# A change to a kernel

A Trainium2 kernel in raw Bass. Each change is traced through the code before it is run; then its result is given, and at the end why.

## The inputs

From the reference program:

~~~python
D_MODEL = 1024
BATCH = 1
SEQ = 1024
DEPTH = 1
CHUNK = 64
Q_BLOCK = 128
SB_HEAD_DIM = 64
SB_WIDTH = D_MODEL // 2
SB_HEADS = SB_WIDTH // SB_HEAD_DIM
GLA_HEADS = 4
GLA_K_WIDTH = D_MODEL // 4
GLA_V_WIDTH = D_MODEL // 2
GLA_KEY_DIM = GLA_K_WIDTH // GLA_HEADS
GLA_VAL_DIM = GLA_V_WIDTH // GLA_HEADS
GLA_RANK = 16
GLA_GATE_TEMP = 16.0
N_BRANCH = 2
EPS = 1e-6
IN_SPLITS = (SB_WIDTH, SB_WIDTH, SB_WIDTH, SB_WIDTH,
             GLA_K_WIDTH, GLA_K_WIDTH, GLA_V_WIDTH, GLA_V_WIDTH,
             GLA_RANK,
             D_MODEL, D_MODEL)
N_IN = 4 * SB_WIDTH + 2 * GLA_K_WIDTH + 2 * GLA_V_WIDTH + GLA_RANK + N_BRANCH * D_MODEL
kernel_name = "stickbreak_gla_gated_hybrid"
_drawn_inputs = setup_inputs
def setup_inputs(seed: int = 0) -> dict:
    key = jax.random.key(seed)
    ks = jax.random.split(key, 12)
    f32 = jnp.float32
    x = jax.random.normal(ks[0], (BATCH, SEQ, D_MODEL), f32)
    g_pre = 1.0 + 0.02 * jax.random.normal(ks[1], (DEPTH, D_MODEL), f32)
    w_in = jax.random.normal(ks[2], (DEPTH, D_MODEL, N_IN), f32) * D_MODEL ** -0.5
    b_gate = 0.01 * jax.random.normal(ks[3], (DEPTH, N_BRANCH * D_MODEL), f32)
    w_alpha_up = jax.random.normal(ks[4], (DEPTH, GLA_RANK, GLA_K_WIDTH), f32) * GLA_RANK ** -0.5
    b_alpha_up = 0.01 * jax.random.normal(ks[5], (DEPTH, GLA_K_WIDTH), f32)
    g_gla_norm = 1.0 + 0.02 * jax.random.normal(ks[6], (DEPTH, GLA_VAL_DIM), f32)
    w_o_sb = jax.random.normal(ks[7], (DEPTH, SB_WIDTH, D_MODEL), f32) * SB_WIDTH ** -0.5
    w_o_gla = jax.random.normal(ks[8], (DEPTH, GLA_V_WIDTH, D_MODEL), f32) * GLA_V_WIDTH ** -0.5
    w_out = jax.random.normal(ks[9], (DEPTH, D_MODEL, D_MODEL), f32) * D_MODEL ** -0.5
    g_final = 1.0 + 0.02 * jax.random.normal(ks[10], (D_MODEL,), f32)
    return {"x": x, "g_pre": g_pre, "w_in": w_in, "b_gate": b_gate,
            "w_alpha_up": w_alpha_up, "b_alpha_up": b_alpha_up, "g_gla_norm": g_gla_norm,
            "w_o_sb": w_o_sb, "w_o_gla": w_o_gla, "w_out": w_out, "g_final": g_final}
def setup_inputs(seed=0):
    import zlib
    import numpy as np
    out = dict(_drawn_inputs(seed))
    spreads = {}
    factors = {'g_pre': 3.721,
     'b_gate': 28.864,
     'b_alpha_up': 24.25,
     'g_gla_norm': 23.582,
     'g_final': 8.487}
    for name, (base, spread) in spreads.items():
        noise = np.random.default_rng([zlib.crc32(name.encode()), seed]).standard_normal(out[name].shape)
        drawn = base * np.exp(spread * noise) if base else spread * noise
        out[name] = __import__('jax').numpy.asarray(drawn.astype(out[name].dtype))
    for name, factor in factors.items():
        out[name] = (out[name] * factor).astype(out[name].dtype)
    return out
~~~

## The kernel

This version passes the check below. Parts that the changes do not touch are left out, as marked.

~~~python
from contextlib import ExitStack
import concourse.bass as bass
from concourse import mybir
ALU = mybir.AluOpType
ACT = mybir.ActivationFunctionType
F32 = mybir.dt.float32
F32R = mybir.dt.float32r
BF16 = mybir.dt.bfloat16
I32 = mybir.dt.int32
P = 128
HALF = 512
NEG = -1.0e30
EPS = 1e-6
D = 1024
SEQ = 1024
# ... lines 16 to 19 left out
DV = 128
CH = 64
RANK = 16
KT = D // P
# ... lines 24 to 38 left out
STACK_STEPS = (9, 14)
SECOND_STEPS = (1, 3)
# ... lines 41 to 92 left out
NP = 7
# ... lines 94 to 97 left out
OP_STEPS = 9
WHOLE_PAIRS = 1
# ... lines 100 to 117 left out
def stickbreak_gla_hybrid(nc, x, g_pre, w_in, b_gate, w_alpha_up, b_alpha_up, g_gla_norm,
# ... lines 119 to 125 left out
    with ExitStack() as ctx:
# ... lines 127 to 139 left out
        stats = at("stats", 25.75, [P, 64])
# ... lines 141 to 144 left out
        F = 124
# ... lines 146 to 189 left out
        mT = at("mT", F + 40, [P, KT, SEQ])
# ... lines 191 to 214 left out
        OUT_AT = (F + 16, F + 28, 0, 4, F, F + 4, F + 8)
        om_hi = [at(f"om_hi{o}", kb, [P, 4, P], F32R) for o, kb in enumerate(OUT_AT)]
        om_lo = [at(f"om_lo{o}", kb + 2, [P, 4, P], F32R) for o, kb in enumerate(OUT_AT)]
        os3 = at("os3", F + 80, [P, 4, P])
        os2 = at("os2", F + 12, [P, 4, P])
        o_sum = at("o_sum", F + 14, [P, HALF])
        x_res = at("x_res", 8, [P, 4, D])
        g_fin = at("g_fin", F + 72, [P, D])
        junk5 = at("junk5", F + 76, [P, D])
        g_fin_row = at("g_fin_row", F + 76, [1, D])
# ... lines 225 to 298 left out
        m_ready = sem("m_ready")
# ... lines 300 to 312 left out
        m_step = sem("m_step")
# ... lines 314 to 318 left out
        mt_lo = sem("mt_lo")
# ... lines 320 to 327 left out
        os_ready = sem("os_ready")
        om_high = sem("om_high")
        om_low = sem("om_low")
# ... lines 331 to 333 left out
        fin_loaded = sem("fin_loaded")
        fin_bc = sem("fin_bc")
        xr_loaded = [sem("xr_loaded0"), sem("xr_loaded1")]
        o5_ready = sem("o5_ready")
        o5_free = sem("o5_free")
        ss5 = sem("ss5")
        rstd5 = sem("rstd5")
        y_done = sem("y_done")
        tail_step = sem("tail_step")
        tail_out = sem("tail_out")
# ... lines 344 to 359 left out
        def _(sp):
# ... lines 361 to 461 left out
            for v in range(1, NP):
# ... lines 463 to 468 left out
                sp.wait_ge(m_step, 3 * v)
# ... lines 470 to 475 left out
            def load_res(p):
                if p >= 2:
                    sp.wait_ge(stored[p % 2], 32)
                for side in range(2):
                    sp.dma_start(x_res[:, 2 * (p % 2) + side, :], x_rows[2 * p + side]).then_inc(xr_loaded[p % 2], 16)
            def store(p, side, done):
                sp.wait_ge(y_done, done)
                sp.dma_start(out_rows[2 * p + side], x_res[:, 2 * (p % 2) + side, :]).then_inc(stored[p % 2], 16)
            sp.wait_ge(wout_l, 3)
            sp.dma_start(g_fin_row[0:1, :], g_final.rearrange("(a d) -> a d", a=1)).then_inc(fin_loaded, 16)
# ... lines 486 to 489 left out
            sp.wait_ge(m_step, 3 * NP + 5)
# ... lines 491 to 493 left out
            if WHOLE_PAIRS == 2:
                load_res(1)
            for p in range(4):
                if p == WHOLE_PAIRS - 1:
                    sp.wait_ge(o5_ready, 4 * WHOLE_PAIRS - 2)
# ... lines 499 to 501 left out
                for n in range(2):
                    if p < 3 or n == 0:
                        store(p, n if p < WHOLE_PAIRS else 1 - n, 2 * p + n + 1)
                if p < 2:
                    load_res(p + 2)
            sp.wait_ge(tail_out, 1)
            sp.dma_start(out_rows[ST - 2][:, 0:HALF], x_res[:, 2, 0:HALF]).then_inc(stored[1], 16)
            sp.wait_ge(y_done, ST)
            sp.dma_start(out_rows[ST - 2][:, HALF:D], x_res[:, 2, HALF:D]).then_inc(stored[1], 16)
# ... lines 511 to 513 left out
        def _(pool):
# ... lines 515 to 523 left out
            for k in range(4):
# ... lines 525 to 529 left out
                pool.tensor_tensor(ts[:, 0, :], top[:, HALF:D], top[:, 0:HALF], ALU.subtract).then_inc(wsum_done, 1)
                pool.tensor_tensor(ts[:, 2, :], low[:, HALF:D], top[:, HALF:D], ALU.subtract).then_inc(wsum_done, 1)
                pool.wait_ge(wsum_done, 4 * k + 1)
                pool.tensor_tensor(ts[:, 1, :], low[:, HALF:D], ts[:, 0, :], ALU.subtract).then_inc(wsum_done, 1)
                pool.wait_ge(wsum_done, 4 * k + 3)
                pool.tensor_tensor(ts[:, 3, :], low[:, 0:HALF], ts[:, 1, :], ALU.subtract).then_inc(wsum_done, 1)
            pool.wait_ge(g_done, 8 * PAIRS)
            pool.memset(mask8[:, :, :], 1.0).then_inc(const_done, 1)
            pool.memset(reset[:, :], 1.0).then_inc(const_done, 1)
            pool.memset(sT[:, :, :, :], 0.0).then_inc(const_done, 1)
            pool.wait_ge(const_done, 8)
            pool.affine_select(out=mask8[:, :, :], in_=mask8[:, :, :], compare_op=ALU.is_ge, fill=0.0, base=CH,
                               pattern=[[0, ST], [1, CH]], channel_multiplier=-1).then_inc(const_done, 1)
            pool.wait_ge(const_done, 9)
# ... lines 544 to 569 stand in the diff
            pe.wait_ge(vec_loaded, 64)
            pe.transpose(pj[0][:, 0:27], vec_rows[:, :], ident[0:27, 0:27]).then_inc(vec_turned, 1)
            def turn_first(t):
                pe.wait_ge(x_normed, t + 1)
                for k in range(KT - 1):
                    mm = pe.transpose(first7[k][:, P * t:P * t + P], x_t[:, t, P * k:P * k + P], ident[:, :])
                    if t == 3:
# ... lines 577 to 611 left out
            def low_rank(h, k):
                if k == 0:
                    pe.wait_ge(lr_split, 2)
                for part in (h_hi, h_lo):
                    mm = pe.matmul(sc[0:2 * RANK, HALF * h:HALF * h + HALF], w_lr[:, k, :],
                                   part[:, k, HALF * h:HALF * h + HALF],
                                   start=(k == 0 and part is h_hi), stop=(k == KT - 1 and part is h_lo))
# ... lines 619 to 637 left out
            def pair(i):
                plan = plan_projection()
                for step in range(STEPS):
# ... lines 641 to 668 left out
                    if step >= 3 and step % 2:
# ... lines 670 to 674 left out
                        for b in range(blocks):
                            c0 = P * max(0, b - 2 * g)
                            for part in (wt_hi, wt_lo):
                                mm = pe.matmul(ob[gg % 2][:, c0:256], v_st[:, e, b, :], part[g % 2][:, b, c0:256],
                                               start=(b == 0 and part is wt_hi),
# ... lines 680 to 725 left out
            for ev in gla_events():
# ... lines 727 to 764 left out
                elif kind == "kv":
# ... lines 766 to 769 left out
                    for c in range(NCH - 1):
                        row, b = CH * (c % 2), c // 2
# ... lines 772 to 778 left out
                elif kind == "o":
# ... lines 780 to 782 left out
                    for b0 in (0, 4):
# ... lines 784 to 788 left out
                        for b in range(b0, b0 + 4):
                            for e in range(2):
                                own = slice(HD * e, HD * e + HD)
# ... lines 792 to 870 left out
            for c, (t, e) in enumerate(WHOLE_TILES):
                part = 1 - e
# ... lines 873 to 875 left out
                if c >= 4:
                    pe.wait_ge(o5_free, c - 3)
                if t and e:
                    pe.wait_ge(mt_lo, t + 2)
                for u in range(KT):
                    k = KT - 1 - u
                    if t == 0 and u % 2 == 0:
                        pe.wait_ge(wout_l, 4 * part + u // 2 + 1)
                    if c == 0 and k in (0, KT - 1):
                        pe.wait_ge(mt_lo, 1 if k else 2)
                    for p in range(3):
                        mm = pe.matmul(ring4[c % 4], (m_lo if p == 2 else m_hi)[t % 2][:, k, :],
                                       (wout_lo if p == 1 else wout_hi)[part][:, u, :],
                                       start=(u == 0 and p == 0), stop=(u == KT - 1 and p == 2))
                mm.then_inc(o5_ready, 1)
            w11 = (wout_hi[1][:, 0:4, :], wout_lo[1][:, 0:4, :])
            w21 = (wout_hi[1][:, 4:KT, :], wout_lo[1][:, 4:KT, :])
            w22 = (wout_hi[0][:, 4:KT, :], wout_lo[0][:, 4:KT, :])
            wt1, wt2, wt3, wt4 = [(hi[:, :, :], lo[:, :, :]) for hi, lo in tw]
# ... lines 895 to 901 stand in the diff
                    pe.wait_ge(comb, 5 * NP + 1)
                    pe.wait_ge(sig_a, 2 * NP)
                if o == 0 and n == 1:
                    pe.wait_ge(o5_free, 4 * WHOLE_PAIRS)
                if o == 0 and n == 2:
                    pe.wait_ge(pair_step, OP_STEPS)
                if o in READ_BY:
                    pe.wait_ge(pair_step, OP_STEPS * n + READ_BY[o])
                if n == 0 and o in TW_LOW:
                    pe.wait_ge(tw_low, TW_LOW[o])
                pe.wait_ge(om_low, NP * n + o + 1)
                bank_of = gate_banks[n % 2][OUT_BANK[o]]
                for j in range(4):
                    for q in range(3):
                        mm = pe.matmul(bank_of, (om_lo if q == 2 else om_hi)[o][:, 3 - j, :],
# ... lines 917 to 919 left out
            for p in range(WHOLE_PAIRS, 4):
# ... lines 921 to 923 left out
        def _(act):
# ... lines 925 to 929 left out
            act.activation(scratch[:, :], stats[:, 63:64], ACT.Sqrt)
            def row_norms(tiles):
                for t in tiles:
# ... lines 933 to 935 left out
                    act.activation(junk[:, :], x_t[:, t, :], ACT.Square, accum_out=stats[:, t:t + 1])\
                        .then_inc(sq_done, 1)
                    act.wait_ge(sq_done, 2 * t + 1)
                    act.activation(stats[:, 8 + t:9 + t], stats[:, t:t + 1], ACT.Sqrt,
                                   bias=stats[:, 63:64], scale=1.0 / D).then_inc(sq_done, 1)
            def h_high(rounds):
                for r in rounds:
                    g, k = r // KT, r % KT
                    act.wait_ge(tr_ready, r + 1)
                    act.activation(h_hi[:, k, HALF * g:HALF * g + HALF], x_bank(r)[:, :], ACT.Copy,
                                   scale=cols[:, k:k + 1]).then_inc(tr_act, 1)
            def high_part(n, slot, loads, done_sem, done):
# ... lines 948 to 950 left out
                act.activation(w_hi[:, slot, :, :], w_raw[:, slot, :, :], ACT.Copy).then_inc(hi_done, 1)
            def stage(dst, c, h, bank):
                act.wait_ge(proj_ready, c + 1)
                act.activation(dst[:, HALF * h:HALF * h + 256], pj[bank][:, 0:256], ACT.Copy).then_inc(proj_act, 1)
            def stack(e, part):
                own = slice(HD * e, HD * e + HD)
                if part == 0:
                    act.activation(q_st[e][own, :], stage_q[own, :], ACT.Copy).then_inc(stack_hi, 1)
                else:
                    act.activation(k_hi[e][own, :], stage_k[own, :], ACT.Copy).then_inc(stack_hi, 1)
            def stage_whole(dst, c, h):
# ... lines 962 to 964 left out
                act.activation(dst[:, lo:mid], pj[h][:, 0:256], ACT.Copy).then_inc(proj_act, 1)
                act.activation(dst[:, mid:hi], pj[h][:, 256:HALF], ACT.Copy).then_inc(proj_free, 1)
            def lr_quarters(h):
                act.wait_ge(lr_ready, h + 1)
                act.activation(lr_p[64 * h:64 * h + 2 * RANK, :], sc[0:2 * RANK, HALF * h:HALF * h + 256],
                               ACT.Copy).then_inc(lr_out, 1)
# ... lines 971 to 977 left out
            act.activation(w_lr[:, :, 0:RANK], lr_raw[:, :, :], ACT.Copy).then_inc(lr_split, 1)
            row_norms([6])
            act.wait_ge(raw2_loaded, 16)
            act.activation(w2_hi[:, :, :], w2_raw[:, :, :], ACT.Copy).then_inc(hi_done, 1)
# ... lines 982 to 991 left out
            for part in range(2):
                stack(0, part)
# ... lines 994 to 998 left out
            def pair(i, last):
                plan = plan_projection()
                dsts = [None, stage_q, stage_k, v_t]
                act.activation(scratch[:, :], stats[:, 63:64], ACT.Sigmoid)
                for step in range(STEPS):
                    if step < 16:
                        keys = (step % 8 + 1) * P
                        act.wait_ge(scores_ready, 16 * i + step + 1)
                        act.activation(surv[:, step % 2, 0:keys], sc[:, 0:keys], ACT.Sigmoid, scale=-HD ** -0.5)
                        act.activation(beta[:, step % 2, 0:keys], sc[:, 0:keys], ACT.Sigmoid, scale=HD ** -0.5)\
                            .then_inc(sig_done, 1)
                    for n, r in enumerate(ROUNDS):
                        if r[0] == "v" and r[1] == step:
                            act.wait_ge(tr_ready, RPP * i + R0 + n + 1)
                            act.activation(v_st[:, :, 4 * r[2]:4 * r[2] + 4, 0:HD],
                                           tr[n % 2][:, :].rearrange("p (b e d) -> p e b d", d=HD, e=2),
                                           ACT.Copy).then_inc(tr_act, 1)
                    if step in SECOND_STEPS:
                        stack(1, SECOND_STEPS.index(step))
                    if step in STACK_STEPS and not last:
                        part = STACK_STEPS.index(step)
                        act.wait_ge(proj_free, 8 * i + (12 if part else 10))
# ... lines 1021 to 1035 left out
                    if step >= 3 and step % 2:
# ... lines 1037 to 1039 left out
                        act.activation(o_low[HD * e:HD * e + HD, gg % 2, :], ob[gg % 2][HD:P, 0:256],
                                       ACT.Copy).then_inc(o_copied, 1)
# ... lines 1042 to 1083 left out
            def gate_half(g, h):
                act.wait_ge(gate_ready, 2 * g + h + 1)
                act.activation(gate[:, g, HALF * h:HALF * h + HALF], pj[h][:, :], ACT.Sigmoid,
                               bias=cols[:, 8 + 8 * g:9 + 8 * g]).then_inc(gate_free, 1)
            t1, t2 = t12[:, 0, :], t12[:, 1, :]
            for ev in gla_events():
# ... lines 1090 to 1094 left out
                elif kind == "alpha":
                    hp = ev[1]
                    for j in range(4):
                        act.wait_ge(alpha_ready, 4 * hp + j + 1)
                        act.activation(t1[:, 256 * j:256 * j + 256], ring4[j][:, 0:256], ACT.Abs,
                                       bias=cols[:, 24 + hp:25 + hp]).then_inc(alpha_abs, 1)
# ... lines 1101 to 1123 left out
                elif kind == "norm":
                    act.wait_ge(oi_sum, 4 * ev[1] + 4)
                    act.activation(stats[:, 32:48], stats[:, 16:32], ACT.Sqrt, bias=stats[:, 63:64],
                                   scale=1.0 / DV).then_inc(sq_done, 1)
# ... lines 1128 to 1139 left out
            def wout_high(c):
# ... lines 1141 to 1143 left out
                act.activation(wout_hi[e][:, kk:kk + 2, :], wout_raw[c][:, :, :], ACT.Copy).then_inc(wout_h, 1)
            def split_m0(part):
                ks = slice(1, KT) if part == 0 else slice(0, 1)
                act.wait_ge(m_ready, 2)
                act.wait_ge(m_step, 3 * NP if part else 3 * (NP - 1))
                act.wait_ge(prod_done, NP * (NP - 1) + 2)
                act.activation(m_hi[0][:, ks, :], mT[:, ks, 0:P], ACT.Copy).then_inc(mt_hi, 1)
# ... lines 1151 to 1157 left out
            def copy_y(n, b):
                c = 4 * (n - 31) + b
                act.wait_ge(y_ready, c + 5)
                if c == 0:
                    act.wait_ge(m_ready, 2)
                if c >= 2:
                    act.wait_ge(y_stored[c % 2], 16 * (c // 2))
                act.activation(y_ring[:, c % 2, :], ring4[c % 4], ACT.Copy).then_inc(y_copied, 1)
            t1_hi = h_hi[:, 0:4, HALF:SEQ]
            def high_t(q, dst, src):
                act.wait_ge(t_raw, q)
                act.activation(dst, src, ACT.Copy).then_inc(t_hi, 1)
            def high_item(v, j):
# ... lines 1171 to 1180 left out
                act.activation(gw_hi[j][:, :, :], item_src[j], ACT.Copy).then_inc(item_hi, 1)
# ... lines 1182 to 1201 left out
            def finish_b(v):
                act.wait_ge(comb, 5 * v + 5)
                act.activation(gates2[:, 1, 0:HALF], gates2[:, 1, 0:HALF], ACT.Sigmoid,
                               bias=cols[:, 17 + v:18 + v]).then_inc(sig_b, 1)
            def finish_part(part, done):
                ps = slice(256 * part, 256 * part + 256)
                act.wait_ge(comb, done)
                act.activation(gates2[:, 1, ps], gates2[:, 1, ps], ACT.Sigmoid,
                               bias=cols[:, 16 + NP:17 + NP]).then_inc(sig_b, 1)
            for v in range(NP):
# ... lines 1212 to 1218 left out
                if v:
                    act.wait_ge(m_step, 3 * v - 2)
                act.activation(gates2[:, 0, HALF:SEQ], gate_banks[v % 2][0], ACT.Copy).then_inc(p1_copied, 1)
# ... lines 1222 to 1229 left out
                act.activation(gates2[:, 1, HALF:SEQ], gates2[:, 1, HALF:SEQ], ACT.Sigmoid,
                               bias=cols[:, 17 + v:18 + v]).then_inc(sig_b, 1)
# ... lines 1232 to 1234 left out
                act.activation(gates2[:, 0, 0:HALF], gate_banks[v % 2][0], ACT.Sigmoid,
                               bias=cols[:, 9 + v:10 + v]).then_inc(sig_a, 1)
# ... lines 1237 to 1242 left out
                act.activation(gates2[:, 0, HALF:SEQ], gates2[:, 0, HALF:SEQ], ACT.Sigmoid,
                               bias=cols[:, 9 + v:10 + v]).then_inc(sig_a, 1)
                if v + 1 < NP:
                    high_item(v + 1, 5)
            def split_m(t):
# ... lines 1248 to 1250 left out
                else:
                    act.wait_ge(o5_ready, 2 * (t - 2) + 2)
                    act.wait_ge(m_step, 3 * NP + 5)
                act.activation(m_hi[t % 2][:, :, :], mT[:, :, P * t:P * t + P], ACT.Copy).then_inc(mt_hi, 1)
            def out_source(p, o):
                a, b = slice(2 * P * p, 2 * P * p + P), slice(2 * P * p + P, 2 * P * p + 2 * P)
                return (mT[:, 0:4, a], mT[:, 0:4, b], mT[:, 4:KT, a], mT[:, 4:KT, b], os2[:, :, :], os3[:, :, :],
                        mT[:, 0:4, a])[o]
            def high_out(p, o):
                n = p - WHOLE_PAIRS
                if n == 0:
                    if o < 3:
                        act.wait_ge(prod_done, NP * NP)
                        act.wait_ge(m_step, 3 * NP + 5)
                    if o == 3:
                        act.wait_ge(wout_l, 3)
                    if o >= 4:
                        act.wait_ge(o5_ready, 4 * WHOLE_PAIRS - (0 if o == 6 else 1))
                else:
                    act.wait_ge(out_prod, NP * (n - 1) + o + 1)
                if o >= 3:
                    act.wait_ge(os_ready, 4 * n + (2, 3, 1, 4)[o - 3])
                act.activation(om_hi[o][:, :, :], out_source(p, o), ACT.Copy).then_inc(om_high, 1)
            def high_tw(n):
                act.wait_ge(tw_loaded[n], 16)
                for half in range(2):
# ... lines 1277 to 1283 stand in the diff
            def copy_u2(p):
                n = p - WHOLE_PAIRS
                act.wait_ge(out_prod, NP * n + 5)
                act.wait_ge(pair_step, OP_STEPS * n)
                act.activation(o_sum[:, :], gate_banks[n % 2][1], ACT.Copy).then_inc(u2_copied, 1)
            finish_part(0, 5 * NP)
            finish_part(1, 5 * NP + 1)
            split_m0(1)
            split_m(1)
            wout_high(6)
            wout_high(7)
            for o in range(2):
                high_out(1, o)
# ... lines 1297 to 1311 stand in the diff
                row, done = 2 * (p % 2), OP_STEPS * (p - WHOLE_PAIRS)
                for o in range(4):
                    high_out(p + 1, o)
                copy_u2(p)
                for o in range(4, NP - 1):
                    high_out(p + 1, o)
                act.wait_ge(pair_step, done + 8)
                square(2 * p, row + 1)
                high_out(p + 1, NP - 1)
                act.wait_ge(pair_step, done + 9)
# ... lines 1322 to 1342 stand in the diff
            dve.memset(stats[:, 63:64], EPS).then_inc(cols_ready, 1)
            dve.memset(ramp[:, 0, :], 1.0).then_inc(ramp_step, 1)
            dve.memset(ident[:, :], 0.0).then_inc(ident_ready, 1)
            dve.wait_ge(ramp_step, 1)
            dve.tensor_tensor_scan(ramp[:, 1, :], ramp[:, 0, :], ramp[:, 0, :], 0.0, ALU.mult, ALU.add)\
                .then_inc(ramp_step, 1)
            dve.wait_ge(ramp_step, 2)
# ... lines 1350 to 1352 left out
            for q in range(4):
                qs = slice(32 * q, 32 * q + 32)
                dve.tensor_tensor(ident[qs, qs], ramp[qs, 1, qs], ramp[qs, 2, qs], ALU.is_equal)\
                    .then_inc(ident_ready, 1)
            def norm_rows(tiles):
                for t in tiles:
                    dve.wait_ge(sq_done, 2 * t + 2)
                    dve.reciprocal(stats[:, 8 + t:9 + t], stats[:, 8 + t:9 + t]).then_inc(rstd_ready, 1)
                    dve.wait_ge(rstd_ready, t + 1)
                    dve.tensor_scalar(x_t[:, t, :], x_t[:, t, :], stats[:, 8 + t:9 + t], None, ALU.mult)\
                        .then_inc(x_normed, 1)
            def low_part(n, slot):
                dve.wait_ge(hi_done, n + 1)
                dve.tensor_tensor(w_lo[:, slot, :, :], w_raw[:, slot, :, :], w_hi[:, slot, :, :].bitcast(F32),
                                  ALU.subtract).then_inc(lo_done, 1)
            def h_low(rounds):
                for r in rounds:
                    g, k = r // KT, r % KT
                    hs = slice(HALF * g, HALF * g + HALF)
                    dve.wait_ge(tr_act, r + 1)
                    dve.scalar_tensor_tensor(out=h_lo[:, k, hs], in0=x_bank(r)[:, :], scalar=cols[:, k:k + 1],
                                             in1=h_hi[:, k, hs].bitcast(F32), op0=ALU.mult, op1=ALU.subtract)\
# ... lines 1375 to 1378 left out
            def stack(e, part, done):
                own, other = slice(HD * e, HD * e + HD), slice(HD * (1 - e), HD * (1 - e) + HD)
                dve.wait_ge(stack_hi, done + 1)
                if part == 0:
                    dve.tensor_tensor(q_st[e][other, :], stage_q[own, :], q_st[e][own, :].bitcast(F32),
                                      ALU.subtract).then_inc(stack_ready, 1)
                else:
                    dve.tensor_tensor(k_lo[e][own, :], stage_k[own, :], k_hi[e][own, :].bitcast(F32),
                                      ALU.subtract).then_inc(stack_ready, 1)
# ... lines 1388 to 1401 left out
            dve.tensor_tensor(w_lr[:, :, RANK:2 * RANK], lr_raw[:, :, :], w_lr[:, :, 0:RANK].bitcast(F32),
                              ALU.subtract).then_inc(lr_split, 1)
            norm_rows([6])
            dve.wait_ge(hi_done, 3)
            dve.tensor_tensor(w2_lo[:, :, :], w2_raw[:, :, :], w2_hi[:, :, :].bitcast(F32),
                              ALU.subtract).then_inc(lo_done, 1)
# ... lines 1408 to 1417 left out
            for part in range(2):
                stack(0, part, part)
# ... lines 1420 to 1425 left out
            def pair(i, last):
                plan = plan_projection()
                for step in range(STEPS):
                    if step < 16:
# ... lines 1430 to 1432 left out
                        dve.tensor_tensor_scan(s[:, ::-1], s[:, ::-1], s[:, ::-1], 1.0, ALU.mult, ALU.bypass)\
                            .then_inc(scan_done, 1)
                        dve.wait_ge(scan_done, 16 * i + step + 1)
                        dve.tensor_tensor(beta[:, step % 2, 0:keys], beta[:, step % 2, 0:keys],
                                          surv[:, step % 2, 1:keys + 1], ALU.mult).then_inc(w_ready, 1)
                    for n, r in enumerate(ROUNDS):
                        if r[0] == "v" and r[1] == step:
                            dve.wait_ge(tr_act, RPP * i + R0 + n + 1)
                            vb = slice(4 * r[2], 4 * r[2] + 4)
                            dve.tensor_tensor(v_st[:, :, vb, HD:P],
                                              tr[n % 2][:, :].rearrange("p (b e d) -> p e b d", d=HD, e=2),
                                              v_st[:, :, vb, 0:HD].bitcast(F32), ALU.subtract).then_inc(tr_free, 1)
                    if step in SECOND_STEPS:
                        part = SECOND_STEPS.index(step)
                        stack(1, part, 4 * i + 2 + part)
                    if step in STACK_STEPS and not last:
                        part = STACK_STEPS.index(step)
                        stack(0, part, 4 * i + 4 + part)
                    for j, h, k, p in plan[step]:
# ... lines 1452 to 1456 left out
                        if j == 0:
                            dve.wait_ge(proj_act, c + 1)
                            dve.tensor_tensor(z_silu[:, HALF * h:HALF * h + HALF], pj[h][:, :], z_sig[:, :],
                                              ALU.mult).then_inc(proj_free, 1)
                    if step >= 3 and step % 2:
# ... lines 1462 to 1466 left out
                        dve.tensor_tensor(low, ob[gg % 2][0:HD, 0:256], low, ALU.add).then_inc(o_free, 1)
                        dve.wait_ge(o_free, 8 * i + gg + 3)
                        dve.wait_ge(proj_free, 8 * i + 7 + g // 2)
                        dve.tensor_tensor(G[own, bass.ds(i, 1), 256 * g:256 * g + 256].rearrange("p a c -> p (a c)"),
                                          low, z_silu[own, 256 * g:256 * g + 256], ALU.mult).then_inc(g_done, 1)
                    for n, r in enumerate(ROUNDS):
                        if r[0] == "w" and r[1] == step:
# ... lines 1474 to 1477 left out
                            dve.tensor_tensor(wt_lo[g % 2][:, b0:b0 + nb, qs],
                                              tr[n % 2][:, 0:P * nb].rearrange("p (b q) -> p b q", q=P),
                                              wt_hi[g % 2][:, b0:b0 + nb, qs].bitcast(F32),
                                              ALU.subtract).then_inc(tr_free, 1)
# ... lines 1482 to 1645 left out
            def last_operand(k):
# ... lines 1647 to 1654 left out
                dve.tensor_tensor(a, a, b, ALU.add).then_inc(t_raw, 1)
# ... lines 1656 to 1660 left out
            def weight_sums(v):
# ... lines 1662 to 1664 left out
                dve.tensor_tensor(s3t[:, :, :], a11, a21, ALU.subtract).then_inc(s_ready, 1)
                dve.tensor_tensor(a21, a21, a22, ALU.add).then_inc(s_ready, 1)
                dve.wait_ge(s_ready, 4 * v + 2)
                dve.tensor_tensor(s2t[:, :, :], a21, a11, ALU.subtract).then_inc(s_ready, 1)
                dve.wait_ge(s_ready, 4 * v + 3)
                dve.tensor_tensor(s4t[:, :, :], a12, s2t[:, :, :], ALU.subtract).then_inc(s_ready, 1)
# ... lines 1671 to 1674 left out
            def split_m0(part):
                ks = slice(1, KT) if part == 0 else slice(0, 1)
                dve.wait_ge(mt_hi, part + 1)
                dve.tensor_tensor(m_lo[0][:, ks, :], mT[:, ks, 0:P], m_hi[0][:, ks, :].bitcast(F32),
                                  ALU.subtract).then_inc(mt_lo, 1)
            def wout_low(c):
# ... lines 1681 to 1683 left out
                dve.tensor_tensor(wout_lo[e][:, kk:kk + 2, :], wout_raw[c][:, :, :],
                                  wout_hi[e][:, kk:kk + 2, :].bitcast(F32), ALU.subtract).then_inc(wout_l, 1)
# ... lines 1686 to 1703 left out
            def last_block(v):
                dve.wait_ge(prod_done, NP * v + 7)
                dve.tensor_tensor(s_b1, s_b1, gate_banks[v % 2][3], ALU.add).then_inc(comb, 1)
            def merge_b(v):
                own = KT - 2 - v
                dve.wait_ge(sig_b, 2 * v + 2)
                dve.tensor_tensor(s_b, s_b, y_back[:, 1, :], ALU.mult).then_inc(m_step, 1)
                dve.wait_ge(m_step, 3 * v + 2)
                dve.tensor_tensor(mT[:, own, :], mT[:, own, :], s_b, ALU.add).then_inc(m_step, 1)
            for v in range(NP):
                banks = gate_banks[v % 2]
# ... lines 1715 to 1722 left out
                if v:
                    dve.wait_ge(m_step, 3 * v)
                dve.tensor_tensor(s_b1, s_a2, banks[1], ALU.add).then_inc(comb, 1)
# ... lines 1726 to 1731 left out
                dve.tensor_tensor(s_b2, s_b1, banks[2], ALU.add).then_inc(comb, 1)
# ... lines 1733 to 1742 left out
                dve.tensor_tensor(s_b2, s_b2, banks[3], ALU.add).then_inc(comb, 1)
# ... lines 1744 to 1751 left out
                dve.tensor_tensor(s_a2, s_b1, banks[2], ALU.add).then_inc(comb, 1)
                if v + 1 == NP:
                    wout_low(4)
                if v + 1 < NP:
                    dve.wait_ge(sig_a, 2 * v + 2)
                    dve.wait_ge(back_loaded, 32 * v + 32)
                    dve.tensor_tensor(mT[:, KT - 2 - v, :], s_a, y_back[:, 0, :], ALU.mult).then_inc(m_step, 1)
                    low_item(v + 1, 5)
                    last_block(v)
            def split_m(t):
                dve.wait_ge(mt_hi, t + 2)
                dve.tensor_tensor(m_lo[t % 2][:, :, :], mT[:, :, P * t:P * t + P], m_hi[t % 2][:, :, :].bitcast(F32),
                                  ALU.subtract).then_inc(mt_lo, 1)
            def last_part(part):
                ps = slice(256 * part, 256 * part + 256)
                dve.wait_ge(prod_done, NP * NP)
                dve.tensor_tensor(s_b[:, ps], s_b[:, ps], banks[3][:, ps], ALU.add).then_inc(comb, 1)
            def merge_a(ts):
                dve.wait_ge(sig_a, 2 * NP)
                dve.wait_ge(back_loaded, 32 * NP)
                dve.tensor_tensor(mT[:, 0, ts], s_a[:, ts], y_back[:, 0, ts], ALU.mult).then_inc(m_step, 1)
            def merge_part(ts, gates_done, done):
                dve.wait_ge(sig_b, gates_done)
                dve.tensor_tensor(s_b[:, ts], s_b[:, ts], y_back[:, 1, ts], ALU.mult).then_inc(m_step, 1)
                dve.wait_ge(m_step, done)
                dve.tensor_tensor(mT[:, 0, ts], mT[:, 0, ts], s_b[:, ts], ALU.add).then_inc(m_step, 1)
            def row_sum(c):
                t, e = WHOLE_TILES[c]
                es = slice(HALF * e, HALF * e + HALF)
                if t % 2 == 0 and e:
                    dve.wait_ge(xr_loaded[t // 2], 32)
                dve.wait_ge(o5_ready, c + 1)
                dve.tensor_tensor(x_res[:, t, es], ring4[c % 4], x_res[:, t, es], ALU.add).then_inc(o5_free, 1)
            def out_source(p, o):
                a, b = slice(2 * P * p, 2 * P * p + P), slice(2 * P * p + P, 2 * P * p + 2 * P)
                return (mT[:, 0:4, a], mT[:, 0:4, b], mT[:, 4:KT, a], mT[:, 4:KT, b], os2[:, :, :], os3[:, :, :],
# ... lines 1788 to 1794 stand in the diff
                    dve.wait_ge(tw_high, high_done + half + 1)
                    dve.tensor_tensor(tw[n][1][:, hs, :], tw_raw[n][:, hs, :], tw[n][0][:, hs, :].bitcast(F32),
                                      ALU.subtract).then_inc(tw_low, 1)
            def norm_row(n, row):
                dve.wait_ge(ss5, 2 * n + 2)
                if n >= 2:
                    dve.wait_ge(y_done, n - 1)
                dve.reciprocal(stats[:, 52 + n % 2:53 + n % 2], stats[:, 50 + n % 2:51 + n % 2]).then_inc(rstd5, 1)
                dve.wait_ge(rstd5, n + 1)
                dve.scalar_tensor_tensor(out=x_res[:, row, :], in0=x_res[:, row, :],
                                         scalar=stats[:, 52 + n % 2:53 + n % 2], in1=g_fin[:, :],
                                         op0=ALU.mult, op1=ALU.mult).then_inc(y_done, 1)
            first, second, rest = slice(0, 256), slice(256, HALF), slice(HALF, SEQ)
# ... lines 1808 to 1810 left out
            last_part(1)
            merge_part(first, 2 * NP, 3 * NP - 1)
            split_m0(1)
            split_m(1)
            merge_a(slice(256, SEQ))
            merge_part(second, 2 * NP + 1, 3 * NP + 2)
# ... lines 1817 to 1837 stand in the diff
                banks = gate_banks[n % 2]
                lo, hi = slice(0, HALF), slice(HALF, D)
                xa1, xa2, xb1, xb2 = (x_res[:, row, lo], x_res[:, row, hi], x_res[:, row + 1, lo], x_res[:, row + 1, hi])
                def gather(prods, out, in0, in1, op, after):
                    dve.wait_ge(out_prod, NP * n + prods)
                    if after:
                        dve.wait_ge(pair_step, done + after)
                    dve.tensor_tensor(out, in0, in1, op).then_inc(pair_step, 1)
                def next_low(o):
                    if p < 3:
# ... lines 1848 to 1879 stand in the diff
            dve.wait_ge(y_done, 5)
            dve.reciprocal(stats[:, 52:53], stats[:, 50:51]).then_inc(rstd5, 1)
            dve.wait_ge(rstd5, ST - 1)
            dve.scalar_tensor_tensor(out=x_res[:, 3, :], in0=x_res[:, 3, :], scalar=stats[:, 52:53], in1=g_fin[:, :],
                                     op0=ALU.mult, op1=ALU.mult).then_inc(y_done, 1)
            dve.wait_ge(ss5, 17)
            dve.wait_ge(y_done, 6)
            dve.reciprocal(stats[:, 53:54], stats[:, 51:52]).then_inc(rstd5, 1)
            dve.wait_ge(rstd5, ST)
            dve.scalar_tensor_tensor(out=x_res[:, 2, HALF:D], in0=x_res[:, 2, HALF:D], scalar=stats[:, 53:54],
                                     in1=g_fin[:, HALF:D], op0=ALU.mult, op1=ALU.mult).then_inc(y_done, 1)
_INS = ["x", "g_pre", "w_in", "b_gate", "w_alpha_up", "b_alpha_up", "g_gla_norm",
        "w_o_sb", "w_o_gla", "w_out", "g_final"]
def kernel(**inputs):
# ... lines 1894 to 1902 left out
    args.append(nc.dram_tensor("out_y", (1, SEQ, D), F32, kind="ExternalOutput").ap())
# ... lines 1904 to 1906 left out
~~~

## The check

Each version is built for the chip and then run in the instruction-level simulator with its race detector on. The run must end, and the outputs must be finite and agree with the reference within bounds. A version can fail by a data race, a semaphore race, a deadlock, NaN or inf, wrong values, a read of memory that it has not written, or a refusal by the build. The simulator fills memory that was never written with NaN and refuses most reads of bytes that still belong to an earlier tile.

## Change 1, to the kernel above

~~~diff
--- before.py
+++ after.py
@@ -544,26 +544,9 @@
             pool.affine_select(out=mask8[0:CH, :, :], in_=mask8[0:CH, :, :], compare_op=ALU.is_ge, fill=0.0, base=0,
                                pattern=[[0, ST], [1, CH]], channel_multiplier=-1).then_inc(const_done, 1)
             pool.memset(reset[:, 0:SEQ:CH], 0.0).then_inc(const_done, 1)
-            pool.wait_ge(m_ready, 2)
-            pool.wait_ge(m_step, 3 * NP + 5)
-            for p in range(WHOLE_PAIRS, 4):
-                n = p - WHOLE_PAIRS
-                a, b = slice(2 * P * p, 2 * P * p + P), slice(2 * P * p + P, 2 * P * p + 2 * P)
-                o11, o21, o12, o22 = mT[:, 4:KT, a], mT[:, 4:KT, b], mT[:, 0:4, a], mT[:, 0:4, b]
-                if n:
-                    pool.wait_ge(om_low, NP * (n - 1) + 6)
-                pool.tensor_tensor(os3[:, :, :], o11, o21, ALU.subtract).then_inc(os_ready, 1)
-                pool.wait_ge(os_ready, 4 * n + 1)
-                pool.tensor_tensor(o21, o21, o22, ALU.add).then_inc(os_ready, 1)
-                pool.wait_ge(os_ready, 4 * n + 2)
-                if n == 0:
-                    pool.wait_ge(fin_loaded, 16)
-                    pool.partition_broadcast(g_fin[:, :], g_fin_row[0:1, :], P).then_inc(fin_bc, 1)
-                    pool.wait_ge(o5_ready, 4 * WHOLE_PAIRS)
-                pool.tensor_tensor(os2[:, :, :], o21, o11, ALU.subtract).then_inc(os_ready, 1)
-                pool.wait_ge(os_ready, 4 * n + 3)
-                pool.wait_ge(om_low, NP * n + 1)
-                pool.tensor_tensor(o12, o12, os2[:, :, :], ALU.subtract).then_inc(os_ready, 1)
+            pool.wait_ge(fin_loaded, 16)
+            pool.wait_ge(mt_lo, 3)
+            pool.partition_broadcast(g_fin[:, :], g_fin_row[0:1, :], P).then_inc(fin_bc, 1)
         @block.tensor
         def _(pe):
             pe.wait_ge(ident_ready, 5)
@@ -895,7 +878,7 @@
             out_moving = [w21, wt4, w11, wt1, wt2, wt3, w22]
             OUT_BANK = (0, 3, 1, 2, 1, 3, 2)
             READ_BY = {4: 3, 5: 2, 6: 4}
-            TW_LOW = {1: 2, 3: 8, 4: 6, 5: 4}
+            TW_LOW = {1: 2, 3: 6, 4: 4, 5: 8}
             def out_block(p, o):
                 n = p - WHOLE_PAIRS
                 if o == 0 and n == 0:
@@ -1277,7 +1260,10 @@
                     hs = slice(2 * half, 2 * half + 2)
                     act.activation(tw[n][0][:, hs, :], tw_raw[n][:, hs, :], ACT.Copy).then_inc(tw_high, 1)
             def square(n, row):
-                act.activation(junk5[:, :], x_res[:, row, :], ACT.Square, accum_out=stats[:, 48 + n % 2:49 + n % 2])                    .then_inc(ss5, 1)
+                if n >= 2:
+                    act.wait_ge(rstd5, n - 1)
+                act.activation(junk5[:, :], x_res[:, row, :], ACT.Square, accum_out=stats[:, 48 + n % 2:49 + n % 2])\
+                    .then_inc(ss5, 1)
                 act.wait_ge(ss5, 2 * n + 1)
                 act.activation(stats[:, 50 + n % 2:51 + n % 2], stats[:, 48 + n % 2:49 + n % 2], ACT.Sqrt,
                                bias=stats[:, 63:64], scale=1.0 / D).then_inc(ss5, 1)
@@ -1297,15 +1283,15 @@
             high_tw(3)
             for o in range(2, 4):
                 high_out(1, o)
-            high_tw(2)
             high_tw(1)
-            act.wait_ge(fin_bc, 1)
-            act.wait_ge(o5_free, 3)
-            square(0, 0)
             high_tw(0)
             high_out(1, 5)
             high_out(1, 4)
             high_out(1, 6)
+            high_tw(2)
+            act.wait_ge(fin_bc, 1)
+            act.wait_ge(o5_free, 3)
+            square(0, 0)
             act.wait_ge(o5_free, 4)
             square(1, 1)
             for p in range(WHOLE_PAIRS, 3):
@@ -1322,21 +1308,26 @@
                 square(2 * p + 1, row)
             done, ss = OP_STEPS * (3 - WHOLE_PAIRS), 12
             act.wait_ge(pair_step, done + 3)
-            act.activation(junk5[:, 0:HALF], x_res[:, 2, 0:HALF], ACT.Square, accum_out=stats[:, 54:55])                .then_inc(ss5, 1)
+            act.activation(junk5[:, 0:HALF], x_res[:, 2, 0:HALF], ACT.Square, accum_out=stats[:, 54:55])\
+                .then_inc(ss5, 1)
             copy_u2(3)
             act.wait_ge(pair_step, done + 8)
             act.wait_ge(ss5, ss + 1)
             act.activation(junk5[:, :], x_res[:, 3, :], ACT.Square, accum_out=stats[:, 48:49]).then_inc(ss5, 1)
             act.wait_ge(ss5, ss + 2)
-            act.activation(stats[:, 50:51], stats[:, 48:49], ACT.Sqrt, bias=stats[:, 63:64], scale=1.0 / D)                .then_inc(ss5, 1)
+            act.activation(stats[:, 50:51], stats[:, 48:49], ACT.Sqrt, bias=stats[:, 63:64], scale=1.0 / D)\
+                .then_inc(ss5, 1)
             act.wait_ge(pair_step, done + 9)
-            act.activation(junk5[:, HALF:D], x_res[:, 2, HALF:D], ACT.Square, accum_out=stats[:, 55:56])                .then_inc(ss5, 1)
+            act.activation(junk5[:, HALF:D], x_res[:, 2, HALF:D], ACT.Square, accum_out=stats[:, 55:56])\
+                .then_inc(ss5, 1)
             act.wait_ge(tail_step, 1)
             act.wait_ge(ss5, ss + 4)
-            act.activation(stats[:, 51:52], stats[:, 55:56], ACT.Sqrt, bias=stats[:, 56:57], scale=1.0 / D)                .then_inc(ss5, 1)
+            act.activation(stats[:, 51:52], stats[:, 55:56], ACT.Sqrt, bias=stats[:, 56:57], scale=1.0 / D)\
+                .then_inc(ss5, 1)
             act.wait_ge(rstd5, ST)
             act.wait_ge(tail_step, 2)
-            act.activation(x_res[:, 2, 0:HALF], x_res[:, 2, 0:HALF], ACT.Copy, scale=stats[:, 53:54])                .then_inc(tail_out, 1)
+            act.activation(x_res[:, 2, 0:HALF], x_res[:, 2, 0:HALF], ACT.Copy, scale=stats[:, 53:54])\
+                .then_inc(tail_out, 1)
         @block.vector
         def _(dve):
             dve.sem_inc(o_free, 2)
@@ -1788,7 +1779,8 @@
                         mT[:, 0:4, a])[o]
             def low_out(p, o, nth):
                 dve.wait_ge(om_high, NP * (p - WHOLE_PAIRS) + nth + 1)
-                dve.tensor_tensor(om_lo[o][:, :, :], out_source(p, o), om_hi[o][:, :, :].bitcast(F32), ALU.subtract)                    .then_inc(om_low, 1)
+                dve.tensor_tensor(om_lo[o][:, :, :], out_source(p, o), om_hi[o][:, :, :].bitcast(F32), ALU.subtract)\
+                    .then_inc(om_low, 1)
             def low_tw(n, high_done):
                 for half in range(2):
                     hs = slice(2 * half, 2 * half + 2)
@@ -1817,21 +1809,37 @@
             merge_part(rest, 2 * NP + 1, 3 * NP + 4)
             for c in range(5, KT):
                 wout_low(c)
-            row_sum(0)
+            def item_sums(p, part):
+                a, b = slice(2 * P * p, 2 * P * p + P), slice(2 * P * p + P, 2 * P * p + 2 * P)
+                o11, o21, o12, o22 = mT[:, 4:KT, a], mT[:, 4:KT, b], mT[:, 0:4, a], mT[:, 0:4, b]
+                n = p - WHOLE_PAIRS
+                if part == 0:
+                    if n == 0:
+                        dve.wait_ge(m_step, 3 * NP + 5)
+                    else:
+                        dve.wait_ge(om_low, NP * n)
+                    dve.tensor_tensor(os3[:, :, :], o11, o21, ALU.subtract).then_inc(os_ready, 1)
+                    dve.wait_ge(os_ready, 4 * n + 1)
+                    dve.tensor_tensor(o21, o21, o22, ALU.add).then_inc(os_ready, 1)
+                else:
+                    dve.wait_ge(os_ready, 4 * n + 2)
+                    if n == 0:
+                        dve.wait_ge(o5_ready, 4 * WHOLE_PAIRS)
+                    dve.tensor_tensor(os2[:, :, :], o21, o11, ALU.subtract).then_inc(os_ready, 1)
+                    dve.wait_ge(os_ready, 4 * n + 3)
+                    dve.wait_ge(om_low, NP * n + 1)
+                    dve.tensor_tensor(o12, o12, os2[:, :, :], ALU.subtract).then_inc(os_ready, 1)
+            item_sums(1, 0)
             low_out(1, 0, 0)
             low_out(1, 1, 1)
-            row_sum(1)
             low_tw(3, 0)
             low_out(1, 2, 2)
-            row_sum(2)
             low_out(1, 3, 3)
-            low_tw(2, 2)
-            low_tw(1, 4)
-            row_sum(3)
-            low_tw(0, 6)
-            low_out(1, 4, 5)
-            low_out(1, 5, 4)
-            low_out(1, 6, 6)
+            row_sum(0)
+            row_sum(1)
+            low_tw(1, 2)
+            item_sums(1, 1)
+            low_tw(0, 4)
             for p in range(WHOLE_PAIRS, 4):
                 n = p - WHOLE_PAIRS
                 row, done = 2 * (p % 2), OP_STEPS * n
@@ -1848,32 +1856,50 @@
                         low_out(p + 1, o, o)
                 dve.wait_ge(xr_loaded[p % 2], 32 * (p // 2 + 1))
                 gather(1, xa1, banks[0], xa1, ALU.add, 0)
+                if n == 0:
+                    low_out(1, 4, 5)
+                    low_out(1, 5, 4)
                 gather(2, xb2, xb2, banks[3], ALU.subtract, 0)
-                next_low(0)
-                next_low(1)
+                if n == 0:
+                    low_out(1, 6, 6)
+                else:
+                    next_low(0)
+                    next_low(1)
                 gather(3, xa1, banks[1], xa1, ALU.add, 1)
                 if n == 0:
-                    dve.wait_ge(fin_bc, 1)
-                for m in range(2):
-                    if n == 0:
-                        if p == 1 or m:
-                            norm_row(2 * p - 2 + m, 2 * ((p - 1) % 2) + m)
-                    else:
+                    low_tw(2, 6)
+                    gather(4, xb2, banks[2], xb2, ALU.add, 2)
+                    row_sum(2)
+                    row_sum(3)
+                    next_low(0)
+                    next_low(1)
+                    next_low(2)
+                else:
+                    for m in range(2):
                         norm_row(2 * p - 2 + m, 2 * ((p - 1) % 2) + 1 - m)
-                next_low(2)
-                gather(4, xb2, banks[2], xb2, ALU.add, 2)
+                    next_low(2)
+                    gather(4, xb2, banks[2], xb2, ALU.add, 2)
                 if p == 3:
                     dve.wait_ge(ss5, 13)
-                    dve.tensor_scalar(stats[:, 56:57], stats[:, 54:55], 1.0 / D, EPS, ALU.mult, ALU.add)                        .then_inc(tail_step, 1)
+                    dve.tensor_scalar(stats[:, 56:57], stats[:, 54:55], 1.0 / D, EPS, ALU.mult, ALU.add)\
+                        .then_inc(tail_step, 1)
                     dve.tensor_tensor(xa1, xa1, g_fin[:, 0:HALF], ALU.mult).then_inc(tail_step, 1)
+                else:
+                    item_sums(p + 1, 0)
                 next_low(3)
                 dve.wait_ge(u2_copied, n + 1)
                 gather(5, xa2, o_sum[:, :], xa2, ALU.add, 0)
+                if p < 3:
+                    item_sums(p + 1, 1)
                 next_low(4)
                 gather(6, o_sum[:, :], o_sum[:, :], banks[3], ALU.add, 5)
                 gather(6, xb1, xb1, o_sum[:, :], ALU.add, 6)
                 gather(6, xb2, xb2, o_sum[:, :], ALU.add, 6)
                 next_low(5)
+                if n == 0:
+                    dve.wait_ge(fin_bc, 1)
+                    norm_row(0, 0)
+                    norm_row(1, 1)
                 gather(7, xa2, banks[2], xa2, ALU.add, 5)
                 next_low(6)
             dve.wait_ge(ss5, 15)
~~~

### Trace

1. The diff, hunk by hunk.
 - Pool: the os3/os2/o21/o12 sums go. What stays is a `g_fin` broadcast behind `fin_loaded` 16 and the new `mt_lo` 3.
 - PE: `TW_LOW` becomes {1:2, 3:6, 4:4, 5:8}.
 - ACT `square`: gains `rstd5 >= n - 1` for n >= 2.
 - ACT preamble: tw order 3,1,0,2, and `square(0, 0)` moves behind all `high_out(1, ·)`.
 - ACT tail and `low_out`: line joins only.
 - DVE: `item_sums` writes os3, os2, mT and increments os_ready. `row_sum` 2 and 3, `low_tw(2)`, `low_out(1,4..6)` and `norm_row` 0 and 1 move into the first loop trip.

2. Pool `g_fin`, F+72 to F+76 (196 to 200 KiB). The old order was `m_step` 26, the new one is `mt_lo` 3. `mt_lo` reaches 3 at DVE `split_m(1)`, before `merge_a(slice(256, SEQ))` and two `merge_part`s. Can these still read what lies there?
 - They touch mT (164 to 196), the s_a/s_b sums with gates2, and y_back.
 - gates2 and y_back are indexed [P, 2, SEQ], 8 KiB each. Covering 196 to 200 would mean either overlapping mT below 196 or covering 200 to 204 as well.
 - 200 to 204 is `g_fin_row`, which a DMA fills behind only `wout_l` 3, before SP's `m_step` 26. The tight case is the s_a/s_b views, whose declarations are left out, though their names and gate use point to gates2.
 - PE product operands are finished: `last_part` waits `prod_done` 49 before `split_m(1)`. `wout_low(4)` also precedes it, as it preceded `m_step` 26.
 - No overlap shows in the printed lines.

3. Readers of `g_fin` and `g_fin_row`. `norm_row(0, 0)` follows `dve.wait_ge(fin_bc, 1)`. `junk5` shares 200 to 204 with `g_fin_row`, and ACT waits `fin_bc` before `square(0, 0)`. Both close.

4. The tw counts. ACT order 3,1,0,2 gives `tw_high` 2,4,6,8. DVE `low_tw(3, 0)`, `(1, 2)`, `(0, 4)`, `(2, 6)` wait 1-2, 3-4, 5-6, 7-8 and give `tw_low` 2,4,6,8. `out_moving` has wt4 at item 1, wt1 at 3, wt2 at 4, wt3 at 5, so the needs are 2, 6, 4, 8. They match `TW_LOW`.

5. `high_tw(0)` used to follow `o5_free` 3 on ACT and now does not. Could tw[0] lie over weights that the whole tiles still read? `high_tw` waits `tw_loaded[n]`; the DMAs and the addresses are left out. On DVE, `low_tw(0, 4)` follows `item_sums(1, 1)`, which waits `o5_ready` 4, so the low half is covered. The high half rests on `tw_loaded`; this stays a small unseen risk.

6. `item_sums` for n = 0. Part 0 waits `m_step` 26, all of whose printed increments are DVE's own. The lost `m_ready` 2 reaches DVE through ACT `split_m0`, which waits it before incrementing `mt_hi`, which DVE waits. The pair-1 columns 256:512 are not those of `split_m0` or `split_m(1)` (0:256). The o21 overwrite waits `os_ready` 1. Part 1 waits `os_ready` 2 and `o5_ready` 4 before os2, then `os_ready` 3 and `om_low` 1 before o12, so item 0 is already split. All operands are full-height SBUF tensors, legal on VectorE.

7. os_ready readers. ACT items 3,4,5,6 wait 2,3,1,4, which are add, os2, os3, o12. The increments come from one engine with a wait between dependent ones. Item 5 before 4 on ACT makes them `om_high` 5 and 6. `low_out(1, 4, 5)` waits 6, `low_out(1, 5, 4)` waits 5. Low 4 becomes `om_low` 5, low 5 becomes 6, as PE's `om_low >= o + 1` expects.

8. First trip, deadlock question.
 - In the printed lines whole tiles need only `mt_lo` 3 and `wout_l` up to 8, and `wout_low(7)` precedes `item_sums`. So `o5_ready` reaches 4 without any `row_sum`.
 - gather 1 needs item 0. Lows 4 and 5 need ACT highs 5 and 4, which precede the squares. gather 2 needs item 1 (`tw_low` 2). Low 6 needs high 6. gather 3 needs item 2.
 - `low_tw(2, 6)` needs `high_tw(2)`, also before the squares. gather 4 needs item 3 with `tw_low` 6, already given.
 - `row_sum(2)` and `row_sum(3)` then bring `o5_free` to 4, releasing `square(0, 0)` and `square(1, 1)`.
 - `next_low(0..2)` need ACT `high_out(2, 0..2)`, which follow with `out_prod` 1..3. No cycle so far.

9. Rest of that trip. `item_sums(2, 0)` waits `om_low` 7 and gives `os_ready` 6. ACT `high_out(2, 3)` waits `out_prod` 4 and `os_ready` 6, and low 3 follows. `copy_u2(1)` waits `out_prod` 5: item 4 needs `pair_step` 3, met. gather 5, then `item_sums(2, 1)` waits `om_low` 8 and gives `os_ready` 7, 8. Highs 4 and 5 need `out_prod` 5, 6 and `os_ready` 7, 5. Item 5 needs `pair_step` 2 and `tw_low` 8, both met. The three gather-6 steps reach `pair_step` 8, then `norm_row` 0 and 1 have `ss5` 2 and 4.

10. The new `rstd5` wait. `square(2, ·)` waits `pair_step` 8 and `rstd5` 1. DVE's `norm_row(0, 0)` gives that without needing ACT beyond `square(0, 0)`. `square` rewrites stats[50] only after `norm_row(0)`'s reciprocal; `square(3)` waits `rstd5` 2 for stats[51]. ACT then does `high_out(2, 6)` with `out_prod` 7 and `os_ready` 8. gather 7 gives `pair_step` 9.

11. Middle trip, p = 2, n = 1. SP stores pair 0 on `y_done` 1 and 2, then `load_res(2)`, so `xr_loaded[0]` reaches 64. PE item 0 waits `o5_free` 4, already given. Norms 2 and 3 wait `ss5` 6 and 8, produced before ACT's p = 2 highs. `item_sums(3, 0)` waits `om_low` 14, so every pair-2 low has read os3 and os2 before they are rewritten; ACT's highs precede those lows through `om_high`. `high_out(3, 3)` waits `os_ready` 10, given after gather 4. `square(4)` and `square(5)` wait `rstd5` 3 and 4.

12. Last trip, p = 3. No `item_sums`, no `next_low`. Norms 4 and 5 use `ss5` 10 and 12. The tail square half is released at `pair_step` 21 and gives `ss5` 13, which DVE waits. The tail counts (`ss5` 14 to 17, `rstd5` 7 and 8, `y_done` 5 to 8) are as before.

13. PSUM. The delayed `row_sum` 2 and 3 read ring4 while PE fills `gate_banks[0]`. The PSUM page of the Trainium skill says two engines in one bank and quadrant collide. PE waits `o5_free` 4 before n = 1, which fits ring4 being the other gate set, and n = 0 products could already start before the row sums. Items 4, 5, 6 re-enter banks 1, 3, 2 only after `pair_step` 3, 2, 4, the readers of the earlier contents.

14. Weighing. Every printed count closes, with no cycle. The riskiest new access is the early `g_fin` broadcast: `mt_lo` 3 covers the products, and the placement of mT and `g_fin_row` leaves no room for an 8 KiB gate buffer there. The remaining doubt is the placement of tw[0] and of s_a/s_b, a possible data race. The forecast is a pass.

Verdict before the run: it passes the check (chance of passing: 79 in 100).

### Result

The version passed the check. It also gave the right result on a Trainium2 chip.

## Why change 1 passed

A near version deadlocked:

~~~text
DeadlockException: Deadlock detected!
simulate(): machine quiescent with 23 timeline(s) still parked — deadlock:
  core 0 I-4453: parked on SemWait { wait: SyncWait { sync_type: semaphore, id: 219, ant_name: Some("o5_free"), wait_mode: sem_ge_imm, wait_value: Some(4), wait_reg: None }, receive_overhead_ns: 12 }
  core 0 I-488: parked on SemWait { wait: SyncWait { sync_type: semaphore, id: 222, ant_name: Some("y_done"), wait_mode: sem_ge_imm, wait_value: Some(1), wait_reg: None }, receive_overhead_ns: 0 }
[cut]
~~~

From that version to this one (the hunks that bear on the fault; 4 others are left out):

~~~diff
--- before.py
+++ after.py
@@ -1861,8 +1870,8 @@
                     low_tw(2, 6)
                     gather(4, xb2, banks[2], xb2, ALU.add, 2)
+                    row_sum(2)
+                    row_sum(3)
                     next_low(0)
                     next_low(1)
-                    row_sum(2)
-                    row_sum(3)
                     next_low(2)
                 else:
~~~

The easiest place to break was the first `p` trip on DVE. ACT's queue holds `act.wait_ge(o5_free, 3)`, `square(0, 0)`, `act.wait_ge(o5_free, 4)` and `square(1, 1)` ahead of every `high_out(2, ·)`. Only `row_sum` increments `o5_free` in the printed lines. `next_low(0)` waits `om_high` 8, which `high_out(2, 0)` gives. So `row_sum(2)` and `row_sum(3)` must precede `next_low(0)`.

The near version put them after `next_low(1)`. DVE would wait for `om_high` 8 with `o5_free` at 2, and ACT for `o5_free` 3: a cycle. In the uncut part of the message a wait on `o5_free` 4 is parked. It is likely PE's `pe.wait_ge(o5_free, 4 * WHOLE_PAIRS)` for `n == 1`, since ACT would stop at 3. The parked `y_done` 1 is likely SP's first `store`, starved because `norm_row(0, 0)` is never reached. The DVE and ACT waits are not in the uncut lines.

In the kernel before the change, all four row sums stood ahead of the loop. Here the order `row_sum(2)`, `row_sum(3)`, `next_low(0)` protects it. The deciding rule comes from the code: each queue stops at an unmet wait, so an increment must not stand behind a wait that depends on it.

The trace in hindsight. The forecast was right. Step 8 decided it: "`row_sum(2)` and `row_sum(3)` then bring `o5_free` to 4, releasing `square(0, 0)` and `square(1, 1)`", before `next_low(0..2)`.

Step 2 is false in "a DMA fills behind only `wout_l` 3": SP has earlier passed `sp.wait_ge(m_step, 3 * v)` up to `v` = 6, so `m_step` 18 too. 26 is still not awaited there.

Step 1 is false in that `norm_row` 0 and 1 "move into the first loop trip": the old `n == 0` branch already called them in that trip, after gather 3. They only move later, to just before gather 7.

Step 10's "without needing ACT beyond `square(0, 0)`" holds only for the waits inside `norm_row(0, 0)`. DVE reaches it behind `next_low(5)`, which needs `high_out(2, 5)`, after both squares on ACT. That still stands ahead of `square(2, ·)`, so no cycle follows.

Steps 2, 5 and 13 rested on left-out lines: the s_a/s_b views, the tw addresses and `tw_loaded`, and ring4's banks. The run found no race in any of them. The chip run gave the right result, but does not by itself prove these orders.

To carry over. When row sums or other increments move into a loop trip shared with a second engine, list what that engine's queue holds ahead of the next awaited increment, and check that every increment it needs from the moving engine stands earlier on the moving engine.
